# A change to a kernel

A Trainium2 kernel in Tile. Each change is traced through the code before it is run; then its result is given, and at the end why.

## The inputs

From the reference program:

~~~python
D_MODEL = 2048
BATCH = 1
SEQ = 256
DEPTH = 1
N_DIFF_HEADS = 8
DIFF_QK_DIM = 64
DIFF_V_DIM = 2 * DIFF_QK_DIM
N_DSA_HEADS = 8
DSA_HEAD_DIM = 128
N_IDX_HEADS = 16
IDX_DIM = 64
INDEX_TOPK = 256
D_FF = ((8 * D_MODEL // 3 + 255) // 256) * 256
ROPE_THETA = 500000.0
ROPE_FRACTION = 4
Q_BLOCK = 128
ADA_CHUNKS = 6
RMS_EPS = 1e-6
DIFF_Q = N_DIFF_HEADS * 2 * DIFF_QK_DIM
DIFF_K = N_DIFF_HEADS * 2 * DIFF_QK_DIM
DIFF_V = N_DIFF_HEADS * DIFF_V_DIM
DSA_Q = N_DSA_HEADS * DSA_HEAD_DIM
DSA_K = DSA_HEAD_DIM
DSA_V = DSA_HEAD_DIM
IDX_Q = N_IDX_HEADS * IDX_DIM
IDX_K = IDX_DIM
IDX_W = N_IDX_HEADS
PROJ_SIZES = (DIFF_Q, DIFF_K, DIFF_V, DSA_Q, DSA_K, DSA_V, IDX_Q, IDX_K, IDX_W)
PROJ_TOTAL = sum(PROJ_SIZES)
MIX_WIDTH = DIFF_V + N_DSA_HEADS * DSA_HEAD_DIM
kernel_name = "hybrid_diffattn_dsa_swiglu_adaln"
_drawn_inputs = setup_inputs
def setup_inputs(seed: int = 0) -> dict:
    key = jax.random.key(seed)
    ks = jax.random.split(key, 20)
    f32 = jnp.float32
    def nrm(k, shape, scale):
        return jax.random.normal(k, shape, f32) * scale
    def gain(k, shape):
        return 1.0 + 0.05 * jax.random.normal(k, shape, f32)
    x = jax.random.normal(ks[0], (BATCH, SEQ, D_MODEL), f32)
    c = jax.random.normal(ks[1], (BATCH, D_MODEL), f32)
    offset = jax.random.randint(ks[2], (BATCH, 1), 0, 1024, dtype=jnp.int32)
    positions = (jnp.arange(SEQ, dtype=jnp.int32)[None, :] + offset).astype(jnp.int32)
    return {
        "x": x,
        "c": c,
        "positions": positions,
        "w_ada": nrm(ks[3], (DEPTH, D_MODEL, ADA_CHUNKS * D_MODEL), 0.5 * D_MODEL ** -0.5),
        "b_ada": nrm(ks[4], (DEPTH, ADA_CHUNKS * D_MODEL), 0.02),
        "g_attn_pre": gain(ks[5], (DEPTH, D_MODEL)),
        "g_attn_post": gain(ks[6], (DEPTH, D_MODEL)),
        "g_ffn_pre": gain(ks[7], (DEPTH, D_MODEL)),
        "g_ffn_post": gain(ks[8], (DEPTH, D_MODEL)),
        "w_in": nrm(ks[9], (DEPTH, D_MODEL, PROJ_TOTAL), D_MODEL ** -0.5),
        "lambda_q1": nrm(ks[10], (DEPTH, DIFF_QK_DIM), 0.1),
        "lambda_k1": nrm(ks[11], (DEPTH, DIFF_QK_DIM), 0.1),
        "lambda_q2": nrm(ks[12], (DEPTH, DIFF_QK_DIM), 0.1),
        "lambda_k2": nrm(ks[13], (DEPTH, DIFF_QK_DIM), 0.1),
        "g_diff_sub": gain(ks[14], (DEPTH, DIFF_V_DIM)),
        "w_o": nrm(ks[15], (DEPTH, MIX_WIDTH, D_MODEL), MIX_WIDTH ** -0.5),
        "w_gate": nrm(ks[16], (DEPTH, D_MODEL, D_FF), D_MODEL ** -0.5),
        "w_up": nrm(ks[17], (DEPTH, D_MODEL, D_FF), D_MODEL ** -0.5),
        "w_down": nrm(ks[18], (DEPTH, D_FF, D_MODEL), D_FF ** -0.5),
    }
def setup_inputs(seed=0):
    import zlib
    import numpy as np
    out = dict(_drawn_inputs(seed))
    spreads = {}
    factors = {'g_attn_post': 3.584,
     'g_ffn_pre': 2.887,
     'g_ffn_post': 3.92,
     'lambda_q1': 8.0,
     'lambda_q2': 2.864,
     'g_diff_sub': 4.143}
    for name, (base, spread) in spreads.items():
        noise = np.random.default_rng([zlib.crc32(name.encode()), seed]).standard_normal(out[name].shape)
        drawn = base * np.exp(spread * noise) if base else spread * noise
        out[name] = __import__('jax').numpy.asarray(drawn.astype(out[name].dtype))
    for name, factor in factors.items():
        out[name] = (out[name] * factor).astype(out[name].dtype)
    return out
~~~

## The kernel

This version passes the check below. Parts that the changes do not touch are left out, as marked.

~~~python
import math
from contextlib import ExitStack
import numpy as np
import concourse.bacc as _bacc
import concourse.bass as bass
import concourse.tile as tile
from concourse import mybir
from concourse.bass_utils import run_bass_kernel_spmd as _run
from concourse.masks import make_identity
from concourse._compat import with_exitstack
F32 = mybir.dt.float32
F32R = mybir.dt.float32r
I32 = mybir.dt.int32
BF16 = mybir.dt.bfloat16
AF = mybir.ActivationFunctionType
ALU = mybir.AluOpType
AX = mybir.AxisListType
PSUM = bass.MemoryType.PSUM
P = 128
S = 256
T = 2
D = 2048
KT = D // P
NPROJ = 5456
DFF = 5632
EPS = 1e-6
NEG = -(2.0 ** 100)
TOPK = min(256, S // 4)
C_DQ, C_DK, C_DV, C_SQ, C_SK, C_SV, C_IQ, C_IK, C_IW = (
    0, 1024, 2048, 3072, 4096, 4224, 4352, 5376, 5440)
LAM_INIT = 0.8 - 0.6 * math.exp(-0.3 * 0)
IDX_SCALE = (16 ** -0.5) * (64 ** -0.5)
INV_FREQ = [float(np.float32(500000.0 ** (-(2 * i) / 32.0))) for i in range(16)]
TWO_PI = 2.0 * math.pi
GROUPS = (1, 1, 2, 4, 8)
A_DVE = ()
RATE = (1, 1, 1, 2)
ATT = 1
FRATE = 1
RAW = 5
WB = 3
AHEAD = 2
GF_EVERY = 2
NSPLIT = 4
# ... lines 45 to 48 left out
def layer(ctx, tc, x, c, positions, w_ada, b_ada, g_attn_pre, g_attn_post, g_ffn_pre,
# ... lines 50 to 52 left out
    PE, DVE, ACT, POOL, SP = nc.tensor, nc.vector, nc.scalar, nc.gpsimd, nc.sync
    uid = [0]
    def nm(s):
        uid[0] += 1
        return f"{s}{uid[0]}"
    const = ctx.enter_context(tc.tile_pool(name="const", bufs=1))
    wp = ctx.enter_context(tc.tile_pool(name="wp", bufs=1))
    big = ctx.enter_context(tc.tile_pool(name="big", bufs=1))
    mmp = ctx.enter_context(tc.tile_pool(name="mmp", bufs=4, space=PSUM))
    trp = ctx.enter_context(tc.tile_pool(name="trp", bufs=3, space=PSUM))
    adp = ctx.enter_context(tc.tile_pool(name="adp", bufs=1, space=PSUM))
    def mm_bank():
        return mmp.tile([P, 512], F32, tag="mm", name=nm("mm"))
    def tr_bank():
        return trp.tile([P, 512], F32, tag="tr", name=nm("tr"))
    def ct(shape, name, dt=F32):
        return const.tile(shape, dt, tag=name, name=name)
# ... lines 70 to 77 left out
    M = ct([P, 384], "mask", BF16)
    POOL.memset(M, 0.0)
    for c0 in (0, 256):
        POOL.affine_select(out=M[:, c0:c0 + P], in_=M[:, c0:c0 + P], pattern=[[-1, P]],
                           compare_op=ALU.is_ge, fill=NEG, base=0, channel_multiplier=1)
    warm = ct([P, 1], "warm")
    ACT.activation(warm, nhalf[:, 0:1], AF.Silu)
    sel = ct([P, 2], "sel")
# ... lines 86 to 88 left out
    R1 = wp.tile([64, P], F32, tag="hf", name="rows1", bufs=2)
# ... lines 90 to 92 left out
    xx = big.tile([P, 2, 4096], F32, tag="bigB", name="xx")
# ... lines 94 to 98 left out
    R2 = wp.tile([49, P], F32, tag="hf", name="rows2", bufs=2)
    pos_i = ct([P, T], "pos_i", I32)
    def late_rows():
        SP.dma_start(R2[0:16], g_ffn_pre[0].rearrange("(r p) -> r p", p=P))
        SP.dma_start(R2[16:48], b_rows[48:80])
        SP.dma_start(R2[48:49], g_diff_sub[0:1])
        SP.dma_start(pos_i, positions[0].rearrange("(t p) -> p t", p=P))
    def to_cols(rows, n, name):
        tr = tr_bank()
        PE.transpose(tr[:, :n], rows, ident[:n, :n])
        o = ct([P, n], name)
        DVE.tensor_copy(o, tr[:, :n])
        return o
# ... lines 112 to 115 left out
    def rstd(o, ss, n, width, eng=DVE):
        t_ = const.tile([P, n], F32, tag=f"rs{n}", name=nm("rs"), bufs=2)
        eng.tensor_scalar(t_, ss, 1.0 / width, EPS, op0=ALU.mult, op1=ALU.add)
        POOL.tensor_tensor(o, t_, nhalf[:, :n], op=ALU.pow)
    def wload(rows, k0, nk, c0, n, more=None):
        raw = wp.tile([P, 2048], F32, tag="raw", name=nm("raw"), bufs=RAW)
        rv = raw[:, :nk * n].rearrange("p (k n) -> p k n", n=n)
        SP.dma_start(rv, rows[k0 * P:(k0 + nk) * P, c0:c0 + n].rearrange("(k p) n -> p k n", p=P))
        parts = {}
        for a in range(0, nk, 2):
            m = min(2, nk - a)
            step = min(n, 1024 // m)
            for b in range(0, n, step):
                w = min(step, n - b)
                if more is not None and a + m == nk:
                    both = more.tile([P, 2, 1024], F32R, tag="part", name=nm("xhl"))
                    hi, lo = both[:, 0], both[:, 1]
                else:
                    hi = wp.tile([P, 1024], F32R, tag="whi", name=nm("whi"), bufs=WB)
                    lo = wp.tile([P, 1024], F32R, tag="wlo", name=nm("wlo"), bufs=WB)
                hv = hi[:, :m * w].rearrange("p (k n) -> p k n", n=w)
                lv = lo[:, :m * w].rearrange("p (k n) -> p k n", n=w)
                src = rv[:, a:a + m, b:b + w]
                ACT.activation(hv, src, AF.Copy)
                DVE.tensor_tensor(lv, src, hv.bitcast(F32), op=ALU.subtract)
                for i in range(m):
                    for q in range(0, w, 512):
                        e = min(q + 512, w)
                        parts[k0 + a + i, (b + q) // 512] = (hv[:, i, q:e], lv[:, i, q:e])
        return parts
    def mm3(ps, L, lk, t, whi, wlo, start, stop, pin=False):
        hi, lo = L[:, 0, lk, t * P:(t + 1) * P], L[:, 1, lk, t * P:(t + 1) * P]
        i = PE.matmul(ps, lhsT=hi, rhs=whi, start=start, stop=False)
        if pin:
            tc.keep_in_program_order(i)
        PE.matmul(ps, lhsT=hi, rhs=wlo, start=False, stop=False)
        PE.matmul(ps, lhsT=lo, rhs=whi, start=False, stop=stop)
    ada_w = w_ada[0]
    modA = ct([P, 2, KT], "modA")
    modF = ct([P, 2, KT], "modF")
    units, loaded, used, after = [], [0], [0], []
    def ada_block(col0s, n, on_pe, finish, brow=None):
        st = {}
        kk = 2048 // n
        nu = KT // kk
        nb = len(col0s)
        def new_acc(b):
            st["acc", b] = wp.tile([P, 1024], F32, tag="aacc", name=nm("aacc"), bufs=2)
        def load(b, u):
            if u == 0 and brow is not None and (b == 0 or not on_pe):
                new_acc(b)
                if not on_pe:
                    POOL.memset(st["acc", b][:, :n], 0.0)
                SP.dma_start(st["acc", b][0:1, :n], brow)
            raw = wp.tile([P, 2048], F32, tag="raw", name=nm("raw"), bufs=RAW)
            st[b, u] = raw.rearrange("p (k n) -> p k n", n=n)
            SP.dma_start(st[b, u], ada_w[u * kk * P:(u + 1) * kk * P, col0s[b]:col0s[b] + n]
                         .rearrange("(k p) n -> p k n", p=P))
        def use(b, u):
            if u == 0 and b == 0 and on_pe:
                st["ps"] = adp.tile([P, 512], F32, tag="ad", name=nm("ad"))
            if u == 0 and brow is None and not on_pe:
                new_acc(b)
            for i in range(kk):
                k = u * kk + i
                w = st[b, u][:, i, :]
                if on_pe:
                    j = k % 4
                    extra = brow is not None and j == 0
                    PE.matmul(st["ps"][32 * j:32 * j + 32, :n], lhsT=c33[:, k, 1 - b:33 - b], rhs=w,
                              start=(b == 0 and k < 4), stop=(b == nb - 1 and k >= 12 and not extra),
                              tile_position=(0, 32 * j))
                    continue
                acc = st["acc", b][:, :n]
                if k == 0 and brow is None:
                    DVE.tensor_scalar(acc, w, csil[:, 0:1], None, op0=ALU.mult)
                else:
                    DVE.scalar_tensor_tensor(acc, w, csil[:, k:k + 1], acc, op0=ALU.mult, op1=ALU.add)
            if u == nu - 1 and b == nb - 1:
                if on_pe:
                    if brow is None:
                        new_acc(0)
                    acc = st["acc", 0]
                    if brow is not None:
                        PE.matmul(st["ps"][0:32, :n], lhsT=ident[0:1, 0:32], rhs=acc[0:1, :n],
                                  start=False, stop=True, tile_position=(0, 0))
                    ACT.activation(acc[:, :n], st["ps"][:, :n], AF.Copy)
                    after.append(lambda: finish([acc]))
                else:
                    after.append(lambda: finish([st["acc", b] for b in range(nb)]))
        for b in range(nb):
            for u in range(nu):
                units.append((lambda b=b, u=u: load(b, u), lambda b=b, u=u: use(b, u)))
    def ada_loads():
        while loaded[0] < min(len(units), used[0] + AHEAD):
            units[loaded[0]][0]()
            loaded[0] += 1
    def ada_finish():
        while after:
            after.pop(0)()
    def ada_step(n=1):
        for _ in range(n):
            ada_finish()
            ada_loads()
            if used[0] < len(units):
                units[used[0]][1]()
                used[0] += 1
        ada_loads()
    def ada_until(n):
        if used[0] < n:
            ada_step(n - used[0])
        ada_finish()
    def ada_cols(dst, chunk, bcol, g, col, n, on_pe):
        m, k0 = n // P, col // P
        def finish(accs):
            ps = tr_bank()
            for i in range(m):
                if len(accs) == 1:
                    PE.matmul(ps[:, 2 * i:2 * i + 2], lhsT=accs[0][:, i * P:(i + 1) * P], rhs=sel,
                              start=True, stop=True)
                else:
                    for b in range(2):
                        PE.matmul(ps[:, 2 * i + b:2 * i + b + 1], lhsT=accs[b][:, i * P:(i + 1) * P],
                                  rhs=ones[:, 0:1], start=True, stop=True)
            d = dst[:, :, k0:k0 + m]
            DVE.tensor_tensor(d, ps[:, :2 * m].rearrange("p (m b) -> p b m", b=2),
                              bcol.rearrange("p (b k) -> p b k", b=2)[:, :, k0:k0 + m], op=ALU.add)
            DVE.scalar_tensor_tensor(d[:, 1], d[:, 1], 1.0, g[:, k0:k0 + m], op0=ALU.add, op1=ALU.mult)
        ada_block([chunk * D + col, (chunk + 1) * D + col], n, on_pe, finish)
    def ada_gate(G, chunk, col, n):
        c0 = chunk * D + col
        def finish(accs):
            for a in range(0, n, 512):
                ps = tr_bank()
                PE.matmul(ps, lhsT=ones, rhs=accs[0][:, a:a + 512], start=True, stop=True)
                g = G[:, col + a:col + a + 512]
                DVE.tensor_tensor(g, ps, g, op=ALU.mult)
        ada_block([c0], n, False, finish, b_ada[0:1, c0:c0 + n])
    ph1 = ExitStack()
    pp = ph1.enter_context(tc.tile_pool(name="pp", bufs=1))
    c33 = pp.tile([P, 528], F32, tag="nsel", name="c33").rearrange("p (k n) -> p k n", n=33)
    POOL.memset(c33, 0.0)
    DVE.tensor_copy(c33[:, :, 1], csil)
    ssx = ct([P, T], "ssx")
    rx = ct([P, T], "rx")
    for t in range(T):
        ACT.activation(xx[:, 1, 2048 * t:2048 * t + 2048], xs[:, t], AF.Square, accum_out=ssx[:, t:t + 1])
    rstd(rx, ssx, T, D)
    for t in range(T):
        DVE.tensor_scalar(xs[:, t], xs[:, t], rx[:, t:t + 1], None, op0=ALU.mult)
    for k0 in range(0, KT, 4):
        for t in range(T):
            tr = tr_bank()
# ... lines 269 to 272 left out
    def make_h(H, src, mod, k, qs=slice(0, S), lk=None, on_act=True):
        lk = k if lk is None else lk
        n = qs.stop - qs.start
        hf = wp.tile([P, S], F32, tag="hf", name=nm("hf"), bufs=2)
        hi, lo = H[:, 0, lk, qs], H[:, 1, lk, qs]
        if on_act:
            ACT.activation(hf[:, :n], src, AF.Identity, bias=mod[:, 0, k:k + 1], scale=mod[:, 1, k:k + 1])
            ACT.activation(hi, hf[:, :n], AF.Copy)
        else:
            ACT.activation(hi, src, AF.Identity, bias=mod[:, 0, k:k + 1], scale=mod[:, 1, k:k + 1])
            DVE.tensor_scalar(hf[:, :n], src, mod[:, 1, k:k + 1], mod[:, 0, k:k + 1],
                              op0=ALU.mult, op1=ALU.add)
        DVE.tensor_tensor(lo, hf[:, :n], hi.bitcast(F32), op=ALU.subtract)
    PR = pp.tile([P, T, NPROJ], F32, tag="PR", name="PR")
    Hs = {}
    def group_h(gi, k0, nk):
        H = pp.tile([P, 2, max(GROUPS[gi % 2::2]), S], F32R, tag=f"h{gi % 2}", name=nm("h"))
        for k in range(nk):
            make_h(H, xT[:, k0 + k, :], modA, k0 + k, lk=k)
        Hs[gi] = H
    lam_t = ct([P, 2], "lam_t")
    nlam = ct([P, 1], "nlam")
    def rope(t, c0, heads, d):
        rot = d // 4
        f = rot // 2
        n = heads * rot
        xv = PR[:, t, c0:c0 + heads * d].rearrange("p (h d) -> p h d", d=d)[:, :, :rot] \
            .rearrange("p h (s f) -> p h s f", s=2)
        cst, snt = (cs8, sn8) if f == 8 else (cs, sn)
        m = pp.tile([P, 2, P], F32, tag="on", name=nm("rp"), bufs=2)
        m1, m2 = m[:, 0], m[:, 1]
        v1 = m1[:, :n].rearrange("p (h s f) -> p h s f", s=2, f=f)
        v2 = m2[:, :n].rearrange("p (h s f) -> p h s f", s=2, f=f)
        DVE.tensor_tensor(v1, xv, cst[:, t, None, None, :].to_broadcast([P, heads, 2, f]), op=ALU.mult)
        for s in range(2):
            DVE.tensor_tensor(v2[:, :, s, :], xv[:, :, 1 - s, :],
                               snt[:, t, s, None, :].to_broadcast([P, heads, f]), op=ALU.mult)
        DVE.tensor_tensor(xv, v1, v2, op=ALU.add)
    score = pp.tile([P, 384], F32, tag="score", name="score")
    nselb = pp.tile([P, 384], BF16, tag="nselb", name="nselb")
    iwS = pp.tile([P, T, 16], F32, tag="iwS", name="iwS")
    ikT = pp.tile([P, S], F32, tag="ikT", name="ikT")
    skT = pp.tile([P, S], F32, tag="skT", name="skT")
    SEG = (slice(0, 128), slice(128, 384))
    acc_started = [False]
    def idx_keys():
        ik2 = pp.tile([P, T, 2, 64], F32, tag="on", name="ik2", bufs=2)
        tr = tr_bank()
        for t in range(T):
            src = PR[:, t, C_IK:C_IK + 64]
            DVE.tensor_copy(ik2[:, t], src[:, None, :].to_broadcast([P, 2, 64]))
            DVE.tensor_scalar(iwS[:, t], PR[:, t, C_IW:C_IW + 16], IDX_SCALE, None, op0=ALU.mult)
            PE.transpose(tr[:, t * P:(t + 1) * P], ik2[:, t].rearrange("p a b -> p (a b)"), ident)
        DVE.tensor_copy(ikT, tr[:, :S])
    def to_T(dst_cols, copy_eng=None):
        tr = tr_bank()
        for i, (t, c0) in enumerate(dst_cols):
            PE.transpose(tr[:, i * P:(i + 1) * P], PR[:, t, c0:c0 + P], ident)
        n = len(dst_cols) * P
        o = pp.tile([P, 512], F32, tag="qT", name=nm("qT"), bufs=2)
        ACT.activation(o[:, :n], tr[:, :n], AF.Copy)
        return o
    def idx_pairs(p0):
        st = {}
        def s0():
            st["q"] = to_T([(0, C_IQ + p0 * P), (1, C_IQ + p0 * P),
                            (0, C_IQ + (p0 + 1) * P), (1, C_IQ + (p0 + 1) * P)])
        def pair(j):
            sc = [tr_bank() for _ in range(2)]
            for t in range(T):
                for i in range(2):
                    r = slice(64 * i, 64 * i + 64)
                    PE.matmul(sc[i][:, SEG[t]], lhsT=st["q"][r, (2 * j + t) * P:(2 * j + t + 1) * P],
                              rhs=ikT[r, :P * (t + 1)], start=True, stop=True)
            for i in range(2):
                rl = pp.tile([P, 384], F32, tag="pT", name=nm("rl"), bufs=2)
                ACT.activation(rl, sc[i][:, :384], AF.Relu)
                h = 2 * (p0 + j) + i
                for t in range(T):
                    w = iwS[:, t, h:h + 1]
                    if not acc_started[0]:
                        DVE.tensor_scalar(score[:, SEG[t]], rl[:, SEG[t]], w, None, op0=ALU.mult)
                    else:
                        DVE.scalar_tensor_tensor(score[:, SEG[t]], rl[:, SEG[t]], w,
                                                 score[:, SEG[t]], op0=ALU.mult, op1=ALU.add)
                acc_started[0] = True
        return [s0, lambda: pair(0), lambda: pair(1)]
    jobs, newjobs, active = [], [], []
    def attn_step(admit=1):
        for _ in range(admit):
            if jobs:
                active.append(jobs.pop(0))
        for j in list(active):
            j.pop(0)()
            if not j:
                active.remove(j)
    def top_k():
        m8 = pp.tile([P, T, 8], F32, tag="m8", name="m8")
        nsel = pp.tile([P, 528], F32, tag="nsel", name="nsel")[:, :384]
        def head():
            tr = tr_bank()
            for t in range(T):
                PE.transpose(tr[:, t * P:(t + 1) * P], PR[:, t, C_SK:C_SK + P], ident)
            DVE.tensor_copy(skT, tr[:, :S])
            DVE.tensor_tensor(score, score, M, op=ALU.add)
        def rounds(r0):
            for r in range(r0, r0 + 2):
                for t in range(T):
                    src = (score if r == 0 else nsel)[:, SEG[t]]
                    DVE.max(m8[:, t], src)
                    DVE.match_replace(nsel[:, SEG[t]], m8[:, t], src, NEG)
        def tail():
            DVE.tensor_tensor(nsel, nsel, score, op=ALU.is_equal)
            DVE.tensor_scalar(nselb, nsel, NEG, None, op0=ALU.mult)
        return [head] + [lambda r=r: rounds(r) for r in range(0, TOPK // 8, 2)] + [tail]
    mixT = [None]
    mixed = set()
    def score_banks(mask, mms):
        sc = [tr_bank() for _ in range(2)]
        for i in range(2):
            PE.matmul(sc[i][:, :384], lhsT=identb, rhs=mask, start=True, stop=False)
        for t in range(T):
            for i in range(2):
                l, r = mms(i, t)
                PE.matmul(sc[i][:, SEG[t]], lhsT=l, rhs=r, start=False, stop=(t == T - 1))
        return sc
    def softmax_parts(sc, scale):
        s = pp.tile([P, 2, 384], F32, tag="sc", name=nm("s"), bufs=2)
        mx = pp.tile([P, 2, T], F32, tag="mx", name=nm("mx"), bufs=2)
        l = pp.tile([P, 2, T], F32, tag="l", name=nm("l"), bufs=2)
        for i in range(2):
            for t in range(T):
                DVE.tensor_reduce(mx[:, i, t:t + 1], sc[i][:, SEG[t]], axis=AX.X, op=ALU.max)
            DVE.tensor_scalar(mx[:, i], mx[:, i], -scale, None, op0=ALU.mult)
            for t in range(T):
                ACT.activation(s[:, i, SEG[t]], sc[i][:, SEG[t]], AF.Exp, bias=mx[:, i, t:t + 1],
                               scale=scale, accum_out=l[:, i, t:t + 1])
        return s, l
    def p_T(s2d):
        tr = tr_bank()
        for i in range(3):
            PE.transpose(tr[:, i * P:(i + 1) * P], s2d[:, i * P:(i + 1) * P], ident)
        o = pp.tile([P, 384], F32, tag="pT", name=nm("pT"), bufs=2)
        ACT.activation(o, tr[:, :384], AF.Copy)
        return o
    def dsa_pair(j):
        mt = mixT[0]
        c0 = C_SQ + 2 * j * P
        st = {}
        def s0():
            st["q"] = to_T([(0, c0), (1, c0), (0, c0 + P), (1, c0 + P)])
        def s1():
            qT = st["q"]
            sc = score_banks(nselb, lambda i, t: (qT[:, (2 * i + t) * P:(2 * i + t + 1) * P],
                                                  skT[:, :P * (t + 1)]))
            st["s"], st["l"] = softmax_parts(sc, 128 ** -0.5)
        def s2():
            s, l = st["s"], st["l"]
            DVE.reciprocal(l, l)
            for i in range(2):
                for t in range(T):
                    DVE.tensor_scalar(s[:, i, SEG[t]], s[:, i, SEG[t]], l[:, i, t:t + 1], None,
                                      op0=ALU.mult)
            st["p"] = [p_T(s[:, i]) for i in range(2)]
        def s3():
            o = tr_bank()
            v0, v1 = PR[:, 0, C_SV:C_SV + P], PR[:, 1, C_SV:C_SV + P]
            for i in range(2):
                pT, b = st["p"][i], 256 * i
                PE.matmul(o[:, b:b + P], lhsT=v0, rhs=pT[:, 0:128], start=True, stop=True)
                PE.matmul(o[:, b + P:b + 256], lhsT=v0, rhs=pT[:, 128:256], start=True, stop=False)
                PE.matmul(o[:, b + P:b + 256], lhsT=v1, rhs=pT[:, 256:384], start=False, stop=True)
            k = 8 + 2 * j
            ov = o.rearrange("p (k q) -> p k q", k=2)
            ACT.activation(mt[:, 0, k:k + 2, :], ov, AF.Copy)
            DVE.tensor_tensor(mt[:, 1, k:k + 2, :], ov, mt[:, 0, k:k + 2, :].bitcast(F32),
                              op=ALU.subtract)
            mixed.update((k, k + 1))
        return [s0, s1, s2, s3]
    def diff_head(h):
        mt = mixT[0]
        cq, ck, cv = C_DQ + h * P, C_DK + h * P, C_DV + h * P
        st = {}
        def s0():
            st["qk"] = to_T([(0, cq), (1, cq), (0, ck), (1, ck)])
        def s1():
            qk = st["qk"]
            sc = score_banks(M, lambda i, t: (qk[64 * i:64 * i + 64, t * P:(t + 1) * P],
                                              qk[64 * i:64 * i + 64, 256:256 + P * (t + 1)]))
            st["s"], st["l"] = softmax_parts(sc, 64 ** -0.5)
        def s2():
            s, l = st["s"], st["l"]
            rl = st["rl"] = pp.tile([P, 2, T], F32, tag="rcp", name=nm("rcp"), bufs=4)
            DVE.reciprocal(rl, l)
            w = pp.tile([P, T], F32, tag="w", name=nm("w"), bufs=2)
            DVE.scalar_tensor_tensor(w, l[:, 0, :], nlam, rl[:, 1, :], op0=ALU.mult, op1=ALU.mult)
            for t in range(T):
                DVE.scalar_tensor_tensor(s[:, 0, SEG[t]], s[:, 1, SEG[t]], w[:, t:t + 1],
                                         s[:, 0, SEG[t]], op0=ALU.mult, op1=ALU.add)
            st["a"] = p_T(s[:, 0])
        def s3():
            aT, rl = st["a"], st["rl"]
            v0, v1 = PR[:, 0, cv:cv + P], PR[:, 1, cv:cv + P]
            o = tr_bank()
            PE.matmul(o[:, 0:P], lhsT=aT[:, 0:128], rhs=v0, start=True, stop=True)
            PE.matmul(o[:, P:256], lhsT=aT[:, 128:256], rhs=v0, start=True, stop=False)
            PE.matmul(o[:, P:256], lhsT=aT[:, 256:384], rhs=v1, start=False, stop=True)
            on = st["on"] = pp.tile([P, T, P], F32, tag="on", name=nm("on"), bufs=2)
            ss = pp.tile([P, T], F32, tag="ss", name=nm("ss"), bufs=2)
            for t in range(T):
                ACT.activation(on[:, t], o[:, t * P:(t + 1) * P], AF.Square, scale=rl[:, 0, t:t + 1],
                               accum_out=ss[:, t:t + 1])
            rs = pp.tile([P, T], F32, tag="rsd", name=nm("rsd"), bufs=2)
            rstd(rs, ss, T, P)
            for t in range(T):
                DVE.tensor_scalar(on[:, t], o[:, t * P:(t + 1) * P], rl[:, 0, t:t + 1], rs[:, t:t + 1],
                                  op0=ALU.mult, op1=ALU.mult)
        def s4():
            tr = tr_bank()
            for t in range(T):
                PE.transpose(tr[:, t * P:(t + 1) * P], st["on"][:, t], ident)
            ACT.activation(mt[:, 0, h, :], tr[:, :S], AF.Copy, scale=g08)
            DVE.scalar_tensor_tensor(mt[:, 1, h, :], tr[:, :S], g08, mt[:, 0, h, :].bitcast(F32),
                                     op0=ALU.mult, op1=ALU.subtract)
            mixed.add(h)
        return [s0, s1, s2, s3, s4]
    Ga = big.tile([P, D], F32, tag="Ga", name="Ga")
    def attend(ci):
        c0 = ci * 512
        for t in range(T):
            if ci == 10:
                rope(t, C_IQ + 12 * 64, 5, 64)
            elif ci == 9:
                rope(t, C_IQ + 4 * 64, 8, 64)
            elif ci == 8:
                rope(t, C_IQ, 4, 64)
                rope(t, C_SK, 1, 128)
            elif ci in (6, 7):
                rope(t, c0, 4, 128)
            elif ci < 4:
                rope(t, c0, 8, 64)
        if ci == 10:
            idx_keys()
            newjobs.append(idx_pairs(6))
        elif ci == 9:
            newjobs.extend([idx_pairs(2), idx_pairs(4)])
        elif ci == 8:
            newjobs.extend([idx_pairs(0), top_k()])
        elif ci in (6, 7):
            newjobs.extend([dsa_pair(2 * (ci - 6) + j) for j in range(2)])
        elif ci in (2, 3):
            newjobs.extend([diff_head(4 * (ci - 2) + j) for j in range(4)])
    sizes = GROUPS
    need, k0 = [], 0
    for gi, nk in enumerate(sizes):
        k = k0
        while k < k0 + nk:
            w = next(w for w in (4, 2, 1) if w <= k0 + nk - k)
            ada_cols(modA, 0, bA, gA, k * P, w * P, gi not in A_DVE)
            k += w
        need.append(len(units))
        k0 += nk
    order = (0, 2, 4, 10, 9, 8, 1, 3, 5, 6, 7)
    while used[0] < need[0]:
        units[used[0]][0]()
        units[used[0]][1]()
        used[0] += 1
    loaded[0] = used[0]
    ada_finish()
    group_h(0, 0, sizes[0])
    late_rows()
    cols2 = to_cols(R2, 49, "cols2")
    gF, bF = cols2[:, 0:16], cols2[:, 16:48]
    g08 = ct([P, 1], "g08")
    DVE.tensor_scalar(g08, cols2[:, 48:49], 1.0 - LAM_INIT, None, op0=ALU.mult)
# ... lines 548 to 560 left out
    for cw in (CW1, CW2, CW3):
        DVE.scalar_tensor_tensor(ang, turn, -cw, ang, op0=ALU.mult, op1=ALU.add)
    for sgn in (1.0, -1.0):
        DVE.tensor_scalar(turn, ang, sgn * math.pi, sgn * -TWO_PI,
                          op0=ALU.is_gt if sgn > 0 else ALU.is_lt, op1=ALU.mult)
        DVE.tensor_tensor(ang, ang, turn, op=ALU.add)
    DVE.tensor_scalar(ang, ang, 3.1415925, -3.1415925, op0=ALU.min, op1=ALU.max)
    sn = ct([P, T, 2, 16], "sn")
# ... lines 569 to 572 left out
    DVE.tensor_tensor(cs, cs, cs, op=ALU.mult)
    DVE.tensor_scalar(cs, cs, -2.0, 1.0, op0=ALU.mult, op1=ALU.add)
    sn8 = ct([P, T, 2, 8], "sn8")
    cs8 = ct([P, T, 8], "cs8")
    DVE.tensor_copy(sn8.rearrange("p t s f -> p (t s) f"),
                    sn.rearrange("p t s f -> p (t s) f")[:, :, ::2])
    DVE.tensor_copy(cs8, cs[:, :, ::2])
    for b in range(2):
        ada_gate(Ga, 2, b * 1024, 1024)
    need_ga = len(units)
    for b in range(2):
        ada_cols(modF, 3, bF, gF, b * 1024, 1024, False)
        if b == 0:
            need_f1 = len(units)
    need_f2 = len(units)
    k0 = 0
    for gi, nk in enumerate(sizes):
        first, last = gi == 0, gi == len(sizes) - 1
        if last:
            mixT[0] = big.tile([P, 2, KT, S], F32R, tag="bigB", name="mixT")
            tc.keep_in_program_order(SP.dma_start(Ga, g_attn_post[0].partition_broadcast(P)))
        if gi == 2:
            lamv = wp.tile([P, 4, 64], F32, tag="hf", name="lamv", bufs=2)
            for i, lv in enumerate((lambda_q1, lambda_k1, lambda_q2, lambda_k2)):
                tc.keep_in_program_order(SP.dma_start(lamv[:, i, :], lv[0].partition_broadcast(P)))
        if gi == 3:
            for i in range(2):
                DVE.tensor_tensor(lamv[:, 2 * i], lamv[:, 2 * i], lamv[:, 2 * i + 1], op=ALU.mult)
                DVE.tensor_reduce(lam_t[:, i:i + 1], lamv[:, 2 * i], axis=AX.X, op=ALU.add)
            ACT.activation(lam_t, lam_t, AF.Exp)
            DVE.scalar_tensor_tensor(nlam, lam_t[:, 1:2], -LAM_INIT, lam_t[:, 0:1],
                                     op0=ALU.add, op1=ALU.subtract)
        W = {1: 2048, 2: 1024}.get(nk, 512)
        spans = [(c, min(W, NPROJ - c)) for c in range(0, NPROJ, W)]
        if last:
            spans = [(512 * ci, min(512, NPROJ - 512 * ci)) for ci in order]
        blocks = [(si, a) for si in range(len(spans)) for a in range(k0, k0 + nk, 4)]
        ns = len(blocks)
        banks = {}
        for bi, (si, a) in enumerate(blocks):
            s0, sw = spans[si]
            tl = wload(w_in[0], a, min(4, k0 + nk - a), s0, sw)
            for b in range(0, sw, 512):
                c0, n = s0 + b, min(512, sw - b)
                if a == k0:
                    banks[c0] = [mm_bank() for _ in range(T)]
                for k in range(a, min(a + 4, k0 + nk)):
                    whi, wlo = tl[k, b // 512]
                    for t in range(T):
                        mm3(banks[c0][t][:, :n], Hs[gi], k - k0, t, whi, wlo, k == k0, k == k0 + nk - 1)
                if a + 4 < k0 + nk:
                    continue
                for t in range(T):
                    dst = PR[:, t, c0:c0 + n]
                    if first:
                        ACT.activation(dst, banks[c0][t][:, :n], AF.Copy)
                    else:
                        DVE.tensor_tensor(dst, banks[c0][t][:, :n], dst, op=ALU.add)
                if last:
                    attend(c0 // 512)
            if last:
                ada_step(RATE[bi % len(RATE)])
                for _ in range(ATT):
                    attn_step()
                jobs.extend(newjobs)
                newjobs.clear()
            else:
                lo_, hi_ = need[gi], need[gi + 1]
                goal = lo_ + -(-(hi_ - lo_) * (bi + 1) // max(1, ns - 2))
                if used[0] < min(goal, hi_):
                    ada_step(min(goal, hi_) - used[0])
                elif bi == ns - 2:
                    ada_until(hi_)
                    group_h(gi + 1, k0 + nk, sizes[gi + 1])
        k0 += nk
    mt = mixT[0]
    ssy = ct([P, T, 4], "ssy")
    ry = ct([P, T], "ry")
    def post(bank, t, ci, G, ss, dst, prev=None):
        cs_ = slice(ci * 512, ci * 512 + 512)
        src = bank
        if prev is not None:
            DVE.tensor_tensor(dst[:, t, cs_], bank, dst[:, t, cs_], op=ALU.add)
            src = dst[:, t, cs_]
        j = tr_bank()
        ACT.activation(j, src, AF.Square, accum_out=ss[:, t, ci:ci + 1])
        DVE.tensor_tensor(dst[:, t, cs_], src, G[:, cs_], op=ALU.mult)
    def tail_pair(rows, L, kbase, nk, cs, banks, side, done):
        blocks = [(a, ci) for a in range(0, nk - 4, 4) for ci in cs]
        for a, ci in blocks:
            for (k, _), (whi, wlo) in wload(rows, kbase + a, 4, ci * 512, 512).items():
                for t in range(T):
                    mm3(banks[ci, t], *L(k - kbase), t, whi, wlo, k == kbase, False)
            side()
        tl = {ci: wload(rows, kbase + nk - 4, 4, ci * 512, 512, ph2 if ci == cs[1] else None)
              for ci in cs}
        for t in range(T):
            for ci in cs:
                for (k, _), (whi, wlo) in tl[ci].items():
                    mm3(banks[ci, t], *L(k - kbase), t, whi, wlo, k == kbase, k == kbase + nk - 1,
                        pin=True)
            done[0](t)
        for t in range(T):
            done[1](t)
    def side():
        ada_step(1)
        for _ in range(ATT):
            attn_step()
    def need_mix(ks):
        while not mixed.issuperset(ks):
            attn_step()
    banks = {(ci, t): mm_bank() for ci in (0, 1) for t in range(T)}
    for a in (0, 4, 8, 12):
        need_mix(range(a, a + 4))
        for ci in (0, 1):
            for (k, _), (whi, wlo) in wload(w_o[0], a, 4, ci * 512, 512).items():
                for t in range(T):
                    mm3(banks[ci, t], mt, k, t, whi, wlo, k == 0, k == KT - 1)
            side()
    while jobs or active:
        attn_step()
    ph1.close()
    ph2 = ctx.enter_context(tc.tile_pool(name="ph2", bufs=1))
    x1 = ph2.tile([P, T, D], F32, tag="x1", name="x1")
    for t in range(T):
        tc.keep_in_program_order(SP.dma_start(x1[:, t], xd[:, t]))
    y = ph2.tile([P, T, D], F32, tag="y", name="y")
    ada_until(need_ga)
    for ci in (0, 1):
        for t in range(T):
            post(banks[ci, t], t, ci, Ga, ssy, y)
    H2 = ph2.tile([P, 2, KT, S], F32R, tag="h2", name="h2")
    sst = ct([P, T], "sst")
# ... lines 706 to 708 left out
    dg = [ph2.tile([P, P], F32, tag=f"dg{t}", name=f"dg{t}") for t in range(T)]
    def h2_tiles(t, k0, k1):
        for k in range(k0, k1, 4):
            tr = tr_bank()
            for i in range(4):
                PE.matmul(tr[:, i * P:(i + 1) * P], lhsT=x1[:, t, (k + i) * P:(k + i + 1) * P],
                          rhs=dg[t], start=True, stop=True)
            for i in range(4):
                make_h(H2, tr[:, i * P:(i + 1) * P], modF, k + i, slice(t * P, (t + 1) * P),
                       on_act=i % 2 == 1)
    def residual(t):
        for ci in (2, 3):
            post(banks[ci, t], t, ci, Ga, ssy, y)
        DVE.tensor_reduce(sst[:, t:t + 1], ssy[:, t], axis=AX.X, op=ALU.add)
        rstd(ry[:, t:t + 1], sst[:, t:t + 1], 1, D)
        for h in range(2):
            hs = slice(1024 * h, 1024 * h + 1024)
            DVE.scalar_tensor_tensor(x1[:, t, hs], y[:, t, hs], ry[:, t:t + 1], x1[:, t, hs],
                                     op0=ALU.mult, op1=ALU.add)
            ACT.activation(y[:, t, hs], x1[:, t, hs], AF.Square, accum_out=ss1[:, t, h:h + 1])
        POOL.tensor_tensor(sss[:, t:t + 1], ss1[:, t, 0:1], ss1[:, t, 1:2], op=ALU.add)
        rstd(r1[:, t:t + 1], sss[:, t:t + 1], 1, D, POOL)
        POOL.tensor_scalar(dg[t], ident, r1[:, t:t + 1], None, op0=ALU.mult)
    def first_half(t):
        if t == 0:
            ada_until(need_f1)
        h2_tiles(t, 0, 8)
    banks = {(ci, t): mm_bank() for ci in (2, 3) for t in range(T)}
    tail_pair(w_o[0], lambda k: (mt, k), 0, KT, (2, 3), banks, side, (residual, first_half))
    Gf = big.tile([P, D], F32, tag="Ga", name="Gf")
    tc.keep_in_program_order(SP.dma_start(Gf, g_ffn_post[0].partition_broadcast(P)))
    ssf = ct([P, T, 4], "ssf")
    NG = (4, 4, 3)
    fc = 0
    for gi, ng in enumerate(NG):
        gT = big.tile([P, 2, 16, S], F32R, tag="bigB", name=nm("gT"))
        def gslot(k):
            return gT, k
        parts = {}
        if gi == 0:
            part = [ph2.tile([P, 8, 512], F32, tag="y", name="part"),
                    ph2.tile([P, 8, 512], F32, tag="part", name="part2") if NSPLIT > 2 else None]
# ... lines 751 to 768 left out
        for lc in range(ng):
            c0 = fc * 512
            sil = []
            for wi, w in enumerate((w_gate, w_up)):
# ... lines 773 to 780 left out
                for t in range(T):
# ... lines 782 to 785 left out
                    if wi == 0:
                        s_ = ph2.tile([P, 512], F32, tag="sil", name=nm("sil"), bufs=3)
# ... lines 788 to 801 left out
        if gi == 0:
            ff = ph2.tile([P, T, D], F32, tag="y", name="ff")
        def partial(bank, t, ci):
            dst = ff[:, t, ci * 512:ci * 512 + 512]
            if gi == 0:
                ACT.activation(dst, bank, AF.Copy)
            else:
                DVE.tensor_tensor(dst, bank, dst, op=ALU.add)
        kbase = (fc - ng) * 4
        nk = ng * 4
        last = gi == len(NG) - 1
        for ci in range(2 if last else 4):
# ... lines 814 to 825 left out
    def finish_out(t):
        for ci in (2, 3):
            post(banks[ci, t], t, ci, Gf, ssf, ff, prev=True)
        DVE.tensor_reduce(sst[:, t:t + 1], ssf[:, t], axis=AX.X, op=ALU.add)
        rstd(ry[:, t:t + 1], sst[:, t:t + 1], 1, D)
        for ci in range(4):
            cs_ = slice(ci * 512, ci * 512 + 512)
            DVE.scalar_tensor_tensor(ff[:, t, cs_], ff[:, t, cs_], ry[:, t:t + 1], x1[:, t, cs_],
                                     op0=ALU.mult, op1=ALU.add)
            SP.dma_start(od[:, t, cs_], ff[:, t, cs_])
    banks = {(ci, t): mm_bank() for ci in (2, 3) for t in range(T)}
    tail_pair(w_down[0], gslot, kbase, nk, (2, 3), banks, lambda: None, (finish_out, lambda t: None))
NAMES = ("x", "c", "positions", "w_ada", "b_ada", "g_attn_pre", "g_attn_post", "g_ffn_pre",
         "g_ffn_post", "w_in", "lambda_q1", "lambda_k1", "lambda_q2", "lambda_k2",
         "g_diff_sub", "w_o", "w_gate", "w_up", "w_down")
def kernel(**inputs):
    arrays = {n: np.ascontiguousarray(inputs[n]) for n in NAMES}
    nc = _bacc.Bacc("TRN2", target_bir_lowering=False, num_devices=1)
    args = [nc.dram_tensor(f"in_{n}_dram", a.shape, mybir.dt.from_np(a.dtype),
                           kind="ExternalInput").ap() for n, a in arrays.items()]
    o = nc.dram_tensor("out_0_dram", (1, S, D), F32, kind="ExternalOutput").ap()
    with tile.TileContext(nc, schedule_with_timeline_sim=True) as tc:
        layer(tc, *args, o)
    r = _run(nc, [{f"in_{n}_dram": a for n, a in arrays.items()}], core_ids=[0])
    return r.results[0]["out_0_dram"]
~~~

## The check

Each version is built for the chip and then run in the instruction-level simulator with its race detector on. The run must end, and the outputs must be finite and agree with the reference within bounds. A version can fail by a data race, a semaphore race, a deadlock, NaN or inf, wrong values, a read of memory that it has not written, or a refusal by the build. The simulator fills memory that was never written with NaN and refuses most reads of bytes that still belong to an earlier tile. Tile gives a tile its slot at its first write; tiles of one tag take their slots in the order in which the code first writes them, while other ready work may be reordered; a deadlock over slots is found when the kernel is built.

## Change 1, to the kernel above

~~~diff
--- before.py
+++ after.py
@@ -34,8 +34,7 @@
 TWO_PI = 2.0 * math.pi
 GROUPS = (1, 1, 2, 4, 8)
 A_DVE = ()
-RATE = (1, 1, 1, 2)
-ATT = 1
+RATE = (1,)
 FRATE = 1
 RAW = 5
 WB = 3
@@ -242,7 +241,7 @@
                               bcol.rearrange("p (b k) -> p b k", b=2)[:, :, k0:k0 + m], op=ALU.add)
             DVE.scalar_tensor_tensor(d[:, 1], d[:, 1], 1.0, g[:, k0:k0 + m], op0=ALU.add, op1=ALU.mult)
         ada_block([chunk * D + col, (chunk + 1) * D + col], n, on_pe, finish)
-    def ada_gate(G, chunk, col, n):
+    def ada_gate(G, chunk, col, n, on_pe=False):
         c0 = chunk * D + col
         def finish(accs):
             for a in range(0, n, 512):
@@ -250,10 +249,10 @@
                 PE.matmul(ps, lhsT=ones, rhs=accs[0][:, a:a + 512], start=True, stop=True)
                 g = G[:, col + a:col + a + 512]
                 DVE.tensor_tensor(g, ps, g, op=ALU.mult)
-        ada_block([c0], n, False, finish, b_ada[0:1, c0:c0 + n])
+        ada_block([c0], n, on_pe, finish, b_ada[0:1, c0:c0 + n])
     ph1 = ExitStack()
     pp = ph1.enter_context(tc.tile_pool(name="pp", bufs=1))
-    c33 = pp.tile([P, 528], F32, tag="nsel", name="c33").rearrange("p (k n) -> p k n", n=33)
+    c33 = ct([P, KT, 33], "c33")
     POOL.memset(c33, 0.0)
     DVE.tensor_copy(c33[:, :, 1], csil)
     ssx = ct([P, T], "ssx")
@@ -309,7 +308,7 @@
                                snt[:, t, s, None, :].to_broadcast([P, heads, f]), op=ALU.mult)
         DVE.tensor_tensor(xv, v1, v2, op=ALU.add)
     score = pp.tile([P, 384], F32, tag="score", name="score")
-    nselb = pp.tile([P, 384], BF16, tag="nselb", name="nselb")
+    nselb = []
     iwS = pp.tile([P, T, 16], F32, tag="iwS", name="iwS")
     ikT = pp.tile([P, S], F32, tag="ikT", name="ikT")
     skT = pp.tile([P, S], F32, tag="skT", name="skT")
@@ -356,19 +355,22 @@
                         DVE.scalar_tensor_tensor(score[:, SEG[t]], rl[:, SEG[t]], w,
                                                  score[:, SEG[t]], op0=ALU.mult, op1=ALU.add)
                 acc_started[0] = True
-        return [s0, lambda: pair(0), lambda: pair(1)]
+            done.add(("idx", p0 + j))
+        return set(), [s0, lambda: pair(0), lambda: pair(1)]
     jobs, newjobs, active = [], [], []
-    def attn_step(admit=1):
-        for _ in range(admit):
-            if jobs:
-                active.append(jobs.pop(0))
+    done = set()
+    def attn_step():
+        ready = next((j for j in jobs if done.issuperset(j[0])), None)
+        if ready is not None:
+            jobs.remove(ready)
+            active.append(list(ready[1]))
         for j in list(active):
             j.pop(0)()
             if not j:
                 active.remove(j)
     def top_k():
         m8 = pp.tile([P, T, 8], F32, tag="m8", name="m8")
-        nsel = pp.tile([P, 528], F32, tag="nsel", name="nsel")[:, :384]
+        nsel = pp.tile([P, 384], F32, tag="nsel", name="nsel")
         def head():
             tr = tr_bank()
             for t in range(T):
@@ -383,8 +385,10 @@
                     DVE.match_replace(nsel[:, SEG[t]], m8[:, t], src, NEG)
         def tail():
             DVE.tensor_tensor(nsel, nsel, score, op=ALU.is_equal)
-            DVE.tensor_scalar(nselb, nsel, NEG, None, op0=ALU.mult)
-        return [head] + [lambda r=r: rounds(r) for r in range(0, TOPK // 8, 2)] + [tail]
+            nselb.append(pp.tile([P, 384], BF16, tag="ikT", name="nselb"))
+            DVE.tensor_scalar(nselb[0], nsel, NEG, None, op0=ALU.mult)
+            done.add("sel")
+        return {("idx", i) for i in range(8)}, [head] + [lambda r=r: rounds(r) for r in range(0, TOPK // 8, 2)] + [tail]
     mixT = [None]
     mixed = set()
     def score_banks(mask, mms):
@@ -408,11 +412,12 @@
                 ACT.activation(s[:, i, SEG[t]], sc[i][:, SEG[t]], AF.Exp, bias=mx[:, i, t:t + 1],
                                scale=scale, accum_out=l[:, i, t:t + 1])
         return s, l
-    def p_T(s2d):
+    def p_T(s2d, o=None):
         tr = tr_bank()
         for i in range(3):
             PE.transpose(tr[:, i * P:(i + 1) * P], s2d[:, i * P:(i + 1) * P], ident)
-        o = pp.tile([P, 384], F32, tag="pT", name=nm("pT"), bufs=2)
+        if o is None:
+            o = pp.tile([P, 384], F32, tag="pT", name=nm("pT"), bufs=2)
         ACT.activation(o, tr[:, :384], AF.Copy)
         return o
     def dsa_pair(j):
@@ -423,7 +428,7 @@
             st["q"] = to_T([(0, c0), (1, c0), (0, c0 + P), (1, c0 + P)])
         def s1():
             qT = st["q"]
-            sc = score_banks(nselb, lambda i, t: (qT[:, (2 * i + t) * P:(2 * i + t + 1) * P],
+            sc = score_banks(nselb[0], lambda i, t: (qT[:, (2 * i + t) * P:(2 * i + t + 1) * P],
                                                   skT[:, :P * (t + 1)]))
             st["s"], st["l"] = softmax_parts(sc, 128 ** -0.5)
         def s2():
@@ -448,11 +453,14 @@
             DVE.tensor_tensor(mt[:, 1, k:k + 2, :], ov, mt[:, 0, k:k + 2, :].bitcast(F32),
                               op=ALU.subtract)
             mixed.update((k, k + 1))
-        return [s0, s1, s2, s3]
+        return {"sel"}, [s0, s1, s2, s3]
+    heads = {}
     def diff_head(h):
         mt = mixT[0]
         cq, ck, cv = C_DQ + h * P, C_DK + h * P, C_DV + h * P
         st = {}
+        if not heads:
+            heads["a"] = pp.tile([P, 5, 384], F32, tag="h1", name="aT")
         def s0():
             st["qk"] = to_T([(0, cq), (1, cq), (0, ck), (1, ck)])
         def s1():
@@ -462,16 +470,18 @@
             st["s"], st["l"] = softmax_parts(sc, 64 ** -0.5)
         def s2():
             s, l = st["s"], st["l"]
-            rl = st["rl"] = pp.tile([P, 2, T], F32, tag="rcp", name=nm("rcp"), bufs=4)
+            rl = st["rl"] = pp.tile([P, 2, T], F32, tag="rcp", name=nm("rcp"), bufs=6)
             DVE.reciprocal(rl, l)
             w = pp.tile([P, T], F32, tag="w", name=nm("w"), bufs=2)
             DVE.scalar_tensor_tensor(w, l[:, 0, :], nlam, rl[:, 1, :], op0=ALU.mult, op1=ALU.mult)
             for t in range(T):
                 DVE.scalar_tensor_tensor(s[:, 0, SEG[t]], s[:, 1, SEG[t]], w[:, t:t + 1],
                                          s[:, 0, SEG[t]], op0=ALU.mult, op1=ALU.add)
-            st["a"] = p_T(s[:, 0])
+            p_T(s[:, 0], heads["a"][:, h % 5])
+            done.add(("a", h))
         def s3():
-            aT, rl = st["a"], st["rl"]
+            done.add(("v", h))
+            aT, rl = heads["a"][:, h % 5], st["rl"]
             v0, v1 = PR[:, 0, cv:cv + P], PR[:, 1, cv:cv + P]
             o = tr_bank()
             PE.matmul(o[:, 0:P], lhsT=aT[:, 0:128], rhs=v0, start=True, stop=True)
@@ -495,7 +505,8 @@
             DVE.scalar_tensor_tensor(mt[:, 1, h, :], tr[:, :S], g08, mt[:, 0, h, :].bitcast(F32),
                                      op0=ALU.mult, op1=ALU.subtract)
             mixed.add(h)
-        return [s0, s1, s2, s3, s4]
+        free = {("v", h - 5)} if h >= 5 else set()
+        return (free, [s0, s1, s2]), ({("a", h)}, [s3, s4])
     Ga = big.tile([P, D], F32, tag="Ga", name="Ga")
     def attend(ci):
         c0 = ci * 512
@@ -521,7 +532,12 @@
         elif ci in (6, 7):
             newjobs.extend([dsa_pair(2 * (ci - 6) + j) for j in range(2)])
         elif ci in (2, 3):
-            newjobs.extend([diff_head(4 * (ci - 2) + j) for j in range(4)])
+            for j in range(4):
+                h = 4 * (ci - 2) + j
+                qk, heads[h] = diff_head(h)
+                newjobs.append(qk)
+        elif ci in (4, 5):
+            newjobs.extend([heads[4 * (ci - 4) + j] for j in range(4)])
     sizes = GROUPS
     need, k0 = [], 0
     for gi, nk in enumerate(sizes):
@@ -532,7 +548,7 @@
             k += w
         need.append(len(units))
         k0 += nk
-    order = (0, 2, 4, 10, 9, 8, 1, 3, 5, 6, 7)
+    order = (10, 9, 8, 0, 2, 4, 6, 7, 1, 3, 5)
     while used[0] < need[0]:
         units[used[0]][0]()
         units[used[0]][1]()
@@ -577,13 +593,14 @@
     DVE.tensor_copy(sn8.rearrange("p t s f -> p (t s) f"),
                     sn.rearrange("p t s f -> p (t s) f")[:, :, ::2])
     DVE.tensor_copy(cs8, cs[:, :, ::2])
-    for b in range(2):
-        ada_gate(Ga, 2, b * 1024, 1024)
+    ada_gate(Ga, 2, 0, 512, True)
+    ada_gate(Ga, 2, 512, 512, True)
+    ada_gate(Ga, 2, 1024, 1024)
     need_ga = len(units)
     for b in range(2):
-        ada_cols(modF, 3, bF, gF, b * 1024, 1024, False)
-        if b == 0:
-            need_f1 = len(units)
+        ada_cols(modF, 3, bF, gF, b * 512, 512, True)
+    need_f1 = len(units)
+    ada_cols(modF, 3, bF, gF, 1024, 1024, False)
     need_f2 = len(units)
     k0 = 0
     for gi, nk in enumerate(sizes):
@@ -620,6 +637,8 @@
                     whi, wlo = tl[k, b // 512]
                     for t in range(T):
                         mm3(banks[c0][t][:, :n], Hs[gi], k - k0, t, whi, wlo, k == k0, k == k0 + nk - 1)
+                    if last and k % 2 == 0:
+                        attn_step()
                 if a + 4 < k0 + nk:
                     continue
                 for t in range(T):
@@ -632,8 +651,6 @@
                     attend(c0 // 512)
             if last:
                 ada_step(RATE[bi % len(RATE)])
-                for _ in range(ATT):
-                    attn_step()
                 jobs.extend(newjobs)
                 newjobs.clear()
             else:
@@ -676,18 +693,17 @@
             done[1](t)
     def side():
         ada_step(1)
-        for _ in range(ATT):
-            attn_step()
+        attn_step()
     def need_mix(ks):
         while not mixed.issuperset(ks):
             attn_step()
     banks = {(ci, t): mm_bank() for ci in (0, 1) for t in range(T)}
-    for a in (0, 4, 8, 12):
+    for a in (8, 12, 0, 4):
         need_mix(range(a, a + 4))
         for ci in (0, 1):
             for (k, _), (whi, wlo) in wload(w_o[0], a, 4, ci * 512, 512).items():
                 for t in range(T):
-                    mm3(banks[ci, t], mt, k, t, whi, wlo, k == 0, k == KT - 1)
+                    mm3(banks[ci, t], mt, k, t, whi, wlo, k == 8, k == 7)
             side()
     while jobs or active:
         attn_step()
~~~

### Trace

1. The diff, hunk by hunk.
- `RATE = (1,)`, `ATT` removed: pacing of ada units and attention steps.
- `ada_gate(..., on_pe=False)`: gates may use the `ad` PSUM bank and `c33`.
- `c33` moves from `pp` tag `nsel` to `const`, 16*33*4 = 2112 bytes.
- `nselb` becomes a list; its tile takes tag `ikT`. `nsel` shrinks to 384 columns.
- `idx_pairs`, `top_k`, `dsa_pair`, `diff_head` return (needs, stages); `attn_step` admits the first ready job; `done` records events.
- `p_T` takes a destination; head probabilities go into `heads["a"]`, [P, 5, 384], tag `h1`; `rcp` has 6 buffers.
- `attend` stores V jobs in `heads[h]` and queues them at ci 4, 5. `order` changes.
- Gates: 512 and 512 on PE, 1024 on DVE. `modF`: two 512 blocks on PE, then one 1024 on DVE.
- `attn_step()` runs inside the k loop; the first `w_o` pair takes a = 8, 12, 0, 4.

2. Are all names bound? `done = set()` follows the definition of `idx_pairs`, but `done.add` runs only when a pair runs. `tail_pair` has its own parameter `done`; its `done[0](t)` is local, while `attn_step` sees the outer set. The printed code has no remaining `ATT`, and no call passes `admit`. `heads` mixes the key "a" with integers: the first `diff_head(0)` finds it empty and makes the tile, then `heads[0]` is stored; `diff_head(1)` finds it non-empty. No clash.

3. Does each job read finished columns? ci 10 covers 5120 to 5456: IQ heads 12 to 15, IK and IW, roped as 5 heads, then `idx_keys` and `idx_pairs(6)` (5120 to 5376). ci 9 gives 4608 to 5120 for `idx_pairs(2)` and `(4)`. ci 8 gives SK, SV, IQ 0 to 3. ci 0 then 2 give q, k of heads 0 to 3, ci 4 their V; ci 6, 7 give SQ; 1, 3, 5 the other heads. `heads[4..7]` are stored at ci 3 before ci 5 reads them. Every use follows its span.

4. Can the Python loop spin? Idx events are p0+j for p0 = 0, 2, 4, 6, so 0 to 7, exactly what `top_k` needs. Its six stages end in `done.add("sel")`, which frees the four dsa pairs. Head 5 waits for ("v", 0), whose V job needs ("a", 0); heads 6 and 7 wait for v1, v2. No cycle. `need_mix` and the final `while` terminate, since `jobs.extend(newjobs)` follows the last attend.

5. `nselb` in the `ikT` slot: is `ikT` still read? All pairs are emitted before `top_k` is admitted, and `nselb` is first written in `tail`, after them. 768 bytes fit in 1024. The tile exists when `nselb[0]` is read, because dsa jobs need "sel". `skT` is written in `head`, before that too.

6. `aT` in `h1`: the tag is max(1, 4)*2*256*4 = 8192 bytes; `aT` needs 7680. Its last earlier tenant is `Hs[3]`; the last group uses `h0`. The first write to `aT` is in s2 of head 0, after every matmul of group 3 in the code, so the slot frees. Reuse inside: head 5 writes row 0 two steps after v0's s3 was emitted, and Tile orders that write after the reads.

7. Slots at stage ages. One job is admitted per step and older jobs run first. `qT` lives age 0 to 1 (idx to 2): at age 2 the old one is read before the new one is allocated, so two suffice. `sc` and `l` live 1 to 2. `pT` crosses a step only in dsa (2 to 3), and idx pairs are finished by then; diff heads no longer take it. `on` lives s3 to s4, one at a boundary, leaving one for `rope` and `ik2`. `rcp`: head 6 reuses head 0's buffer and needs v1, which comes after v0 in the queue; head 7 reuses head 1's. No slot is requested ahead of the code that frees it.

8. The PE gate path with `brow` is newly exercised. n = 512, kk = 4, nu = 4. `load` at u = 0 makes the acc and DMAs acc[0:1, :512]. k = 0..3 start quadrants 0..3; lhsT `c33[:, k, 1:33]` has csil in its first column and zeros after, so rows 0, 32, 64, 96 hold partial sums. k = 12 has `extra`, so stop is false; 13, 14, 15 stop. Then lhsT ident[0:1, 0:32], rhs acc[0:1], start False, adds the bias to row 0. The Trainium skill's PSUM page says a start clears the bank only on the quadrants written, so four starts do not disturb each other.

9. Does that K = 1 matmul collide? The PSUM page warns of two different row tiles in one bank at once. The k matmuls use all 128 rows, the bias one sits at row 0 and overlaps those rows; it is not a disjoint row tile. ACT then writes acc[:, :512] fully after the matmul read row 0, both tracked. `ones` sums the four rows plus the bias: correct.

10. `aacc`, two buffers. Loads run 2 ahead: near the end of gate A, A and B are live; gate C's acc comes near B's end, after A's finish. The last `modA` block's acc overlaps only gate A's. The final DVE block takes two at use, after `ada_finish` retired the previous one. Closes.

11. Ada counts: gates 4+4+8 = 16, modF 2*8 = 16, then 16. The last group has 22 blocks, `side` 8 more, so 30 by `ada_until(need_ga)` with 16. `need_f1` = 32 covers k 0..7 of `modF`, what `h2_tiles(t, 0, 8)` reads. Gate finishes read `Ga` after its DMA at the start of the last group. `c33` is used after `ph1.close()`, and as a const it survives. The use of `need_f2` is in lines left out.

12. Accumulation order 8..15, 0..7: start at k == 8, stop at k == 7, first and last per bank. The V reads and mix columns agree with `need_mix`.

13. Space, phase 1. wp: 40960+24576+8192+2048 = 75776. big: 32768+8192 = 40960, with `xs` and `xT` presumably halves of `xx`. pp: 43648+16384+8192+2048+1536+1536+128+1024+1024+4096+3072+64+6144+512 = 89408. That is 206144 without const. Const cannot be formed exactly, as some lines are left out; visible and likely tiles come near 4.6 KB plus 2112, giving about 212.8 KB in decimal thousands against about 208 KiB. Phase 2: 116736 + 89088 + const, about 212.5 thousand. Net phase 1 growth is 2112-576-768+64 = 832. It appears to fit, by very little; this stays the open risk.

14. Weighing: dependencies, slots and values all close. The riskiest new access is the reuse of the `ikT` slot by `nselb`, closed by `return {("idx", i) for i in range(8)}`; next comes the bias matmul, closed by `not extra`. The remaining doubt is a build refusal for space. The forecast is a pass.

Verdict before the run: it passes the check (chance of passing: 80 in 100).

### Result

The version passed the check. It also gave the right result on a Trainium2 chip.

## Why change 1 passed

A near version deadlocked:

~~~text
DeadlockException: Deadlock detected!
Tile nsel_1922 (needed by I-2219, InstMatchReplace from kernel.py::391) is waiting for a slot of tag 'nsel' (without tag= or offset=, a tile's tag is its name) of pool 'pp' (bufs=1); all of that tag's slots are held by c33_117.
Tile whi681_3453 (needed by I-3455, InstActivation from kernel.py::139) is waiting for a slot of tag 'whi' of pool 'wp' (bufs=3); all of that tag's slots are held by whi647_3317, whi649_3321, whi679_3449.
Tile raw730_3725 (needed by I-3726, InstDMACopy from kernel.py::172) is waiting for a slot of tag 'raw' of pool 'wp' (bufs=5); all of that tag's slots are held by raw678_3447, raw703_3549, raw713_3607, raw719_3647, raw725_3687.
[cut]
~~~

From that version to this one (the hunks that bear on the fault; 8 others are left out):

~~~diff
--- before.py
+++ after.py
@@ -254,5 +253,5 @@
     ph1 = ExitStack()
     pp = ph1.enter_context(tc.tile_pool(name="pp", bufs=1))
-    c33 = pp.tile([P, 528], F32, tag="nsel", name="c33").rearrange("p (k n) -> p k n", n=33)
+    c33 = ct([P, KT, 33], "c33")
     POOL.memset(c33, 0.0)
     DVE.tensor_copy(c33[:, :, 1], csil)
@@ -358,24 +357,19 @@
                 acc_started[0] = True
             done.add(("idx", p0 + j))
-        return [s0, lambda: pair(0), lambda: pair(1)]
+        return set(), [s0, lambda: pair(0), lambda: pair(1)]
     jobs, newjobs, active = [], [], []
     done = set()
-    def attn_step(admit=ADMIT):
-        for _ in range(admit):
-            if jobs:
-                active.append(jobs.pop(0))
+    def attn_step():
+        ready = next((j for j in jobs if done.issuperset(j[0])), None)
+        if ready is not None:
+            jobs.remove(ready)
+            active.append(list(ready[1]))
         for j in list(active):
-            what = j[0]
-            if isinstance(what, tuple):
-                if not done.issuperset(what[0]):
-                    continue
-                what = what[1]
-            what()
-            j.pop(0)
+            j.pop(0)()
             if not j:
                 active.remove(j)
     def top_k():
         m8 = pp.tile([P, T, 8], F32, tag="m8", name="m8")
-        nsel = pp.tile([P, 528], F32, tag="nsel", name="nsel")[:, :384]
+        nsel = pp.tile([P, 384], F32, tag="nsel", name="nsel")
         def head():
             tr = tr_bank()
~~~

The easiest place to break is the lifetime of `c33`. The change puts two gates and half of `modF` on PE: `ada_gate(Ga, 2, 0, 512, True)` and `ada_cols(modF, 3, bF, gF, b * 512, 512, True)`. Their matmuls read `c33[:, k, 1 - b:33 - b]`. Counted from the last group, the PE units of `modF` are 17 to 32. Only 22 are used in that group and 8 more beside the first `w_o` pair, so two still read `c33` after `ph1.close()`. `top_k` writes `nsel` long before that.

The near version kept `c33` in pool `pp` under tag `nsel`, bufs=1. Its message has `nsel_1922`, needed by an InstMatchReplace, waiting for a slot held by `c33_117`. The first `DVE.match_replace` needs the slot, while later matmuls in the code still read `c33`. The waits for `whi` and `raw` are likely links of the same deadlock: the DMA that waits for `raw` is an ada load.

`c33 = ct([P, KT, 33], "c33")` gives it its own slot in `const`, so `nsel` waits for no ada unit. The deciding rule comes from the message: a one-slot tag cannot serve a new tile while the old one has readers to come.

The original kernel shared the tag safely: only the `modA` blocks ran on PE, and `ada_until(hi_)` finished them before the last group.

The trace in hindsight. The forecast was right. Step 11 decided it, with "`c33` is used after `ph1.close()`, and as a const it survives"; its counts of 16, 16, 22 and 8 recount correctly. It never asked what sharing tag `nsel` would have done, and step 14 ranked the `ikT` slot as riskiest instead.

Step 6 is false in "two steps after v0's s3 was emitted": ("v", 0) is added after that step's admission, so head 5 is admitted one step later at the earliest and its s2 comes at least three steps after. The conclusion stands.

Step 13 rested on left-out lines for the const sum; its phase 2 figure 89088 recounts from the printed `ph2` tiles. The successful build settles that space suffices. The chip run settles the bias matmul's result in steps 8 and 9.

To carry over. When a change gives a tile new, later readers, check every tile that shares its one-slot tag: if the next tile's first write comes before the last of those readers in the code, and that reader in turn waits for work behind that write, the build deadlocks; then move the write after the reader, or, for one, give the tile its own slot in a pool that stays open.
